# A change to a kernel

A Trainium2 kernel in raw Bass. Each change is traced through the code before it is run; then its result is given, and at the end why.

## The inputs

From the reference program:

~~~python
D_MODEL = 1024
BATCH = 1
SEQ = 2048
DEPTH = 1
DEC_BATCH = 1
DEC_SEQ = 32
PAST_LEN = 1024
CHUNK = 64
PLE_DIM = 256
EPS = 1e-6
N_BRANCH = 3
A_HEAD_DIM = 64
A_HEADS = D_MODEL // 128
A_KV_HEADS = 2
A_WIDTH = A_HEADS * A_HEAD_DIM
A_KV_WIDTH = A_KV_HEADS * A_HEAD_DIM
IDX_HEADS = 4
IDX_DIM = 64
IDX_W_SCALE = (IDX_HEADS * IDX_DIM) ** -0.5
TOPK_MAX = 256
Q_BLOCK = 128
B_WIDTH = D_MODEL // 2
B_GROUPS = 4
B_CHUNK = 128
C_WIDTH = D_MODEL // 2
C_CONV = 31
SPLIT_WIDTHS = (A_WIDTH, A_KV_WIDTH, A_KV_WIDTH, IDX_HEADS * IDX_DIM, IDX_DIM, IDX_HEADS, A_WIDTH,
                2 * B_WIDTH, B_WIDTH, 2 * C_WIDTH, C_WIDTH, N_BRANCH * D_MODEL)
IN_COLS = sum(SPLIT_WIDTHS)
kernel_name = "hybrid_dsa_gmlp_conformer_stream_step"
_drawn_inputs = setup_inputs
def setup_inputs(seed: int = 0) -> dict:
    key = jax.random.key(seed)
    ks = jax.random.split(key, 32)
    f32 = jnp.float32
    def nrm(k, shape, scale):
        return jax.random.normal(k, shape, f32) * scale
    return {
        'x_prompt': nrm(ks[0], (BATCH, SEQ, D_MODEL), 1.0),
        'x_sample': nrm(ks[1], (DEC_BATCH, DEC_SEQ, D_MODEL), 1.0),
        'cache_k': nrm(ks[2], (DEPTH, DEC_BATCH, PAST_LEN, A_KV_HEADS, A_HEAD_DIM), 1.0),
        'cache_v': nrm(ks[3], (DEPTH, DEC_BATCH, PAST_LEN, A_KV_HEADS, A_HEAD_DIM), 1.0),
        'cache_idx_k': nrm(ks[4], (DEPTH, DEC_BATCH, PAST_LEN, IDX_DIM), 1.0),
        'state_conv': nrm(ks[5], (DEPTH, DEC_BATCH, C_CONV - 1, C_WIDTH), 0.5),
        'p_prompt': nrm(ks[6], (DEPTH, BATCH, SEQ, PLE_DIM), 1.0),
        'p_sample': nrm(ks[7], (DEPTH, DEC_BATCH, DEC_SEQ, PLE_DIM), 1.0),
        'norm_g': 1.0 + nrm(ks[8], (DEPTH, D_MODEL), 0.05),
        'w_in': nrm(ks[9], (DEPTH, D_MODEL, IN_COLS), D_MODEL ** -0.5),
        'gmlp_ln_g': 1.0 + nrm(ks[10], (DEPTH, B_WIDTH), 0.05),
        'gmlp_ln_b': nrm(ks[11], (DEPTH, B_WIDTH), 0.02),
        'gmlp_ws': nrm(ks[12], (DEPTH, B_GROUPS, B_CHUNK, B_CHUNK), B_CHUNK ** -0.5),
        'gmlp_bs': 1.0 + nrm(ks[13], (DEPTH, B_GROUPS, B_CHUNK), 0.05),
        'conv_w': nrm(ks[14], (DEPTH, C_CONV, C_WIDTH), C_CONV ** -0.5),
        'conv_b': nrm(ks[15], (DEPTH, C_WIDTH), 0.02),
        'conv_ln_g': 1.0 + nrm(ks[16], (DEPTH, C_WIDTH), 0.05),
        'conv_ln_b': nrm(ks[17], (DEPTH, C_WIDTH), 0.02),
        'w_branch_a': nrm(ks[18], (DEPTH, A_WIDTH, D_MODEL), A_WIDTH ** -0.5),
        'w_branch_b': nrm(ks[19], (DEPTH, B_WIDTH, D_MODEL), B_WIDTH ** -0.5),
        'w_branch_c': nrm(ks[20], (DEPTH, C_WIDTH, D_MODEL), C_WIDTH ** -0.5),
        'w_out': nrm(ks[21], (DEPTH, D_MODEL, D_MODEL), D_MODEL ** -0.5),
        'ple_norm_g': 1.0 + nrm(ks[22], (DEPTH, D_MODEL), 0.05),
        'w_ple_gate': nrm(ks[23], (DEPTH, D_MODEL, D_MODEL), D_MODEL ** -0.5),
        'w_ple': nrm(ks[24], (DEPTH, PLE_DIM, D_MODEL), PLE_DIM ** -0.5),
        'final_norm_g': 1.0 + nrm(ks[25], (D_MODEL,), 0.05),
    }
def setup_inputs(seed=0):
    import zlib
    import numpy as np
    out = dict(_drawn_inputs(seed))
    spreads = {}
    factors = {'gmlp_ln_b': 2.758,
     'gmlp_bs': 6.35,
     'conv_b': 8.0,
     'conv_ln_g': 5.398,
     'conv_ln_b': 26.67,
     'ple_norm_g': 23.915,
     'cache_k': 3.47}
    for name, (base, spread) in spreads.items():
        noise = np.random.default_rng([zlib.crc32(name.encode()), seed]).standard_normal(out[name].shape)
        drawn = base * np.exp(spread * noise) if base else spread * noise
        out[name] = __import__('jax').numpy.asarray(drawn.astype(out[name].dtype))
    for name, factor in factors.items():
        out[name] = (out[name] * factor).astype(out[name].dtype)
    return out
~~~

## The kernel

This version passes the check below. Parts that the changes do not touch are left out, as marked.

~~~python
from contextlib import ExitStack
import numpy as np
import concourse.bass as bass
import concourse.mybir as mybir
from concourse.alu_op_type import AluOpType as ALU
F32 = mybir.dt.float32
F32R = mybir.dt.float32r
BF16 = mybir.dt.bfloat16
I32 = mybir.dt.int32
I16 = mybir.dt.int16
U16 = mybir.dt.uint16
U8 = mybir.dt.uint8
ACT = mybir.ActivationFunctionType
AX = mybir.AxisListType
P = 128
D = 1024
KD = D // P
SEQ, DEC, PAST = 2048, 32, 1024
TILES = SEQ // P + 1
DT = TILES - 1
TOK = SEQ + DEC
SPAN = 416
EPS = 1e-6
HD = 64
HEADS, KVH, IH = 8, 2, 4
# ... lines 26 to 34 left out
SPANS = [(a, SPAN) for a in range(0, TOK, SPAN)]
# ... lines 36 to 42 left out
class Steps:
    def __init__(self, eng, sem):
        self.eng, self.sem, self.base, self.n = eng, sem, 0, 0
    def did(self, ins):
        ins.then_inc(self.sem, 1)
        self.n += 1
    def wait(self):
        self.eng.wait_ge(self.sem, self.base + self.n)
# ... lines 51 to 54 left out
    vec = steps.eng
# ... lines 56 to 66 left out
class Sbuf:
    def __init__(self, nc, at):
        self.nc, self.at = nc, at
    def __call__(self, name, shape, dt=F32):
        size = {F32: 4, F32R: 4, I32: 4, BF16: 2, I16: 2, U16: 2, U8: 1}[dt]
        n = int(np.prod(shape[1:])) * size
        n = (n + 31) // 32 * 32
        t = self.nc.alloc_sbuf_tensor_at(name, shape, dt, offset=self.at)
        self.at += n
        assert self.at <= self.nc.sbuf_usable_end, (name, self.at)
        return t
def f32(ap):
    return ap.bitcast(F32)
def at(t, n=P):
# ... lines 81 to 85 left out
def doubled(eng, dst, src, sem):
    eng.dma_start(dst[0:HD], src).then_inc(sem, 16)
    eng.dma_start(dst[HD:P], src).then_inc(sem, 16)
def stage_constants(c):
    pos, chunk = c.pos, c.chunk
    made, step = c.sem("c_made"), c.sem("c_step")
# ... lines 92 to 101 left out
LEFT = CONV - 1
# ... lines 103 to 105 left out
CW_SPAN = CONVS // 5
# ... lines 107 to 118 left out
HELD = [(0, 2), (2, 5)]
# ... lines 120 to 145 left out
    before = sum(len(scores_in(i, x)) for i in range(FIRST_SCORE[0], j + 1) for x in range(len(SPANS)) if (i, x) < (j, b))
# ... lines 147 to 159 left out
    at = (j - CONV_FROM) * len(SPANS) + b
# ... lines 161 to 163 left out
    at = int(u * UNIT_SPANS)
    return job_us(CONV_FROM + at // len(SPANS), at % len(SPANS))
MASKED = 1e30
PIECE = 512
# ... lines 168 to 180 left out
        self.fills, self.make, self.add = fills, make, add
def stage_select(c):
    nc, sb = c.nc, Sbuf(c.nc, c.after_convolve)
# ... lines 184 to 196 left out
    S = c.sem
# ... lines 198 to 208 left out
    def sync(sp):
# ... lines 210 to 219 left out
        def units(until):
# ... lines 221 to 270 left out
    def vector(vec):
# ... lines 272 to 279 left out
        def prepare(t):
            n = keys_of(t)
            lo = n - PIECE
# ... lines 283 to 295 left out
        def finish(t, threshold, off):
# ... lines 297 to 313 left out
            vec.scalar_tensor_tensor(out=K[:, n - PIECE:n], in0=iota[:], scalar=q_tail[:, edge(t):edge(t) + 1], in1=K[:, n - PIECE:n],
                                     op0=ALU.subtract, op1=ALU.max).then_inc(done[slot[t]], 1)
# ... lines 316 to 359 left out
def stage_gmlp(c):
    nc, sb = c.nc, Sbuf(c.nc, c.after_convolve)
    RING = 4
# ... lines 363 to 378 left out
    S = c.sem
# ... lines 380 to 391 left out
    def sync(sp, rest_of_units):
        c.wait_for_stored(sp, GATED_UNIT_STORED - 1)
        c.wait_for_selected(sp)
        sp.dma_start(w_raw[:], c.I["gmlp_ws"].rearrange("(g i) j -> i g j", g=4)).then_inc(const_full, 16)
        sp.dma_start(bias[:].rearrange("q g i -> q (g i)"),
                     c.I["gmlp_bs"].rearrange("g i -> (g i)").partition_broadcast(P)).then_inc(const_full, 16)
        sp.dma_start(ln_g[:], c.I["gmlp_ln_g"].partition_broadcast(P)).then_inc(const_full, 16)
        sp.dma_start(ln_b[:], c.I["gmlp_ln_b"].partition_broadcast(P)).then_inc(const_full, 16)
# ... lines 400 to 522 left out
        do(vec.scalar_tensor_tensor(out=tmp[:], in0=tmp[:], scalar=0.25, in1=tmp[:], op0=ALU.mult, op1=ALU.mult))
        do(vec.scalar_tensor_tensor(out=var[:], in0=var[:], scalar=1.0 / BW, in1=tmp[:], op0=ALU.mult, op1=ALU.add))
# ... lines 525 to 551 left out
def stage_swish(c):
    nc, sb = c.nc, Sbuf(c.nc, c.after_project)
    X = len(CONV_SPANS)
# ... lines 555 to 557 left out
    sb = Sbuf(nc, c.after_convolve)
# ... lines 559 to 564 left out
    sb = Sbuf(nc, c.after_keys)
    rstd, tmp = (sb(f"w_{n}", [P, CW_SPAN]) for n in ("rstd", "tmp"))
    YS = len(y)
    S = c.sem
# ... lines 569 to 577 left out
    LAST = (X - 1) * CW_SPAN
# ... lines 579 to 583 left out
    def load_gate(sp, x):
# ... lines 585 to 589 left out
        else:
            sp.dma_start(z[:, :, 0:PROMPT_LAST], gates[:, :, LAST:SEQ]).then_inc(z_full, 16)
            sp.dma_start(z[:, :, DEC_LAST:], gates[:, :, SEQ:TOK]).then_inc(z_full, 16)
    def store(sp, x):
# ... lines 594 to 597 left out
        else:
            sp.dma_start(dst[:, :, LAST:SEQ], src[:, :, 0:PROMPT_LAST]).then_inc(y_stored[x % YS], 16)
            sp.dma_start(dst[:, :, SEQ:TOK], src[:, :, DEC_LAST:]).then_inc(y_stored[x % YS], 16)
# ... lines 601 to 621 left out
    def total(pe, bank, values, sem):
        for s in range(4):
            last = pe.matmul(c.psum[:, bank, 0:CW_SPAN], ones[:], values[:, s, :], start=(s == 0), stop=(s == 3))
        last.then_inc(sem, 1)
# ... lines 626 to 653 left out
    def vector(vec):
# ... lines 655 to 658 left out
        def centre(x):
            vec.wait_ge(summed, x + 1)
            mean = c.psum[:, SUM, 0:CW_SPAN].unsqueeze(1).to_broadcast([P, 4, CW_SPAN])
            vec.tensor_tensor(y[x % YS][:], y[x % YS][:], mean, ALU.subtract).then_inc(centred, 1)
# ... lines 663 to 683 left out
        for n, bank in enumerate((5, 7)):
            vec.wait_ge(tail_turned, n + 1)
            vec.tensor_copy(tails[:, :, 2 * n * P:2 * (n + 1) * P].rearrange("q u (s n) -> q s u n", s=2),
                            c.psum[0:LEFT, bank, :].rearrange("q (s u n) -> q s u n", s=2, u=2)).then_inc(tail_copied, 1)
# ... lines 688 to 706 left out
def attend_loads(c):
    NV, HALF = PAST // P + 1, DT // 2
    row = lambda h: Sbuf(c.nc, max(c.after_project, c.scores_at + h * SEQ * 4 + 512 * 4))
# ... lines 710 to 712 left out
    sb = Sbuf(c.nc, c.keys_at)
# ... lines 714 to 720 left out
    def values(sp):
        for g in range(KVH):
            for u in range(2):
                sp.dma_start(c.cache[g][:, :, u, :],
                             c.I["cache_k"].rearrange("(t q g) d -> q t g d", q=P, g=KVH)[:, :, g, :]).then_inc(c.cache_full, 16)
# ... lines 726 to 729 left out
        sp.dma_start(c.vsraw[:, 0:NV - 1, :], c.I["cache_v"].rearrange("(t q g) d -> q t (g d)", q=P, g=KVH)).then_inc(c.vs_full, 16)
        sp.dma_start(c.vsraw[0:DEC, NV - 1, :], c.O["v_sample"].rearrange("(q g) d -> q (g d)", g=KVH)).then_inc(c.vs_full, 16)
    return Operands(keys, values)
def stage_convolve(c):
    nc, sb = c.nc, Sbuf(c.nc, c.after_project)
# ... lines 735 to 737 left out
    zeros, ones = sb("v_zeros", [P, LEFT]), sb("v_ones", [P, LEFT])
# ... lines 739 to 743 left out
    RING = 5
    product = [sb(f"v_product{r}", [P, CW_SPAN]) for r in range(RING)]
# ... lines 746 to 750 left out
    S = c.sem
# ... lines 752 to 759 left out
    def load(sp, u):
# ... lines 761 to 769 left out
        first = x * CW_SPAN - LEFT
# ... lines 771 to 800 left out
    def make(act, u, k):
# ... lines 802 to 814 left out
        if k == 0:
            act.activation(product[n % RING][:], x, ACT.Identity, scale=taps[:, 0:1], bias=taps[:, CONV:CONV + 1]).then_inc(made, 1)
        else:
            act.activation(product[n % RING][:], x, ACT.Identity, scale=taps[:, k:k + 1]).then_inc(made, 1)
    def add(pool, u, k):
# ... lines 820 to 826 left out
        if k in (1, 3):
# ... lines 828 to 830 left out
            pool.tensor_tensor(y[k // 2][:], product[(n - 1) % RING][:], product[n % RING][:], ALU.add).then_inc(added, 1)
        elif k >= 4:
            pool.wait_ge(made, n + 1)
            pool.wait_ge(added, u * ADDED + k - 3)
            pool.tensor_tensor(y[k % 2][:], y[k % 2][:], product[n % RING][:], ALU.add).then_inc(added, 1)
# ... lines 836 to 840 left out
    def load_parameters(sp):
        c.wait_for_early(sp)
        for row, name, n in ((0, "conv_w", CONV), (CONV, "conv_b", 1), (CONV + 1, "conv_ln_g", 1), (CONV + 2, "conv_ln_b", 1)):
            sp.dma_start(par[row:row + n, :], c.I[name]).then_inc(par_full, 16)
        sp.dma_start(state[:], c.I["state_conv"]).then_inc(par_full, 16)
# ... lines 846 to 856 left out
    def fills(pool):
        c.wait_for_early(pool)
        pool.memset(zeros[:], 0.0).then_inc(fills_made, 1)
# ... lines 860 to 863 left out
def stage_trunk(c):
    nc = c.nc
    sb = Sbuf(nc, c.after_hT)
    w_raw = sb("j_w", [P, KD, P])
    w_hi = [sb(f"j_whi{p}", [P, KD, P], F32R) for p in range(2)]
    w_lo = [sb(f"j_wlo{p}", [P, KD, P], F32R) for p in range(2)]
# ... lines 870 to 878 left out
    NS, NAT = PAST + DEC, HD + IH
# ... lines 880 to 884 left out
    S = c.sem
# ... lines 886 to 916 left out
    iqs_ready, product, relu_done, added = (S("i_" + n) for n in ("iqs_ready", "product", "relu_done", "added"))
# ... lines 918 to 924 left out
    IW_GROUPS = [(range(0, 7), 7), (range(7, 14), 5), (range(14, TILES), 6)]
# ... lines 926 to 939 left out
    c.wait_for_early = lambda eng: (eng.wait_ge(product, IH * len(parts(NS))), eng.wait_ge(nat_stored, 32))
# ... lines 941 to 944 left out
    def sync(sp):
        for t in range(TILES):
            if t >= XS:
                sp.wait_ge(normed, t - XS + 1)
            if t == DT:
                sp.dma_start(x_in[t % XS][0:DEC, :], c.I["x_sample"]).then_inc(x_full[t % XS], 16)
            else:
                sp.dma_start(x_in[t % XS][:], c.I["x_prompt"][at(t), :]).then_inc(x_full[t % XS], 16)
            if t == 3:
                sp.dma_start(g_rows[:], c.I["norm_g"].partition_broadcast(P)).then_inc(g_full, 16)
# ... lines 955 to 957 left out
        for u in range(2):
            sp.dma_start(cache[:, :, u, :], c.I["cache_idx_k"].rearrange("(t q) d -> q t d", q=P)).then_inc(cache_full, 16)
# ... lines 960 to 987 left out
        units = select.sync(sp)
# ... lines 989 to 993 left out
    def gpsimd(pool):
        zeros = c.zero[:].unsqueeze(1).to_broadcast([P, KD, P])
        def low(j):
            pool.wait_ge(w_hi_done, j + 1)
            pool.tensor_tensor(w_lo[j % 2][:], w_raw[:], f32(w_hi[j % 2][:]), ALU.subtract).then_inc(w_lo_done, 1)
        for j in range(2):
            pool.wait_ge(w_full, j * 16 + 16)
            pool.tensor_tensor(w_hi[j][:], w_raw[:], zeros, ALU.add).then_inc(w_hi_done, 1)
# ... lines 1002 to 1015 left out
    def scalar(act):
# ... lines 1017 to 1024 left out
        def high(j):
            act.wait_ge(w_full, 16 * j + 16)
            act.wait_ge(bank_full, finished(j - 2))
            act.copy(w_hi[j % 2][:], w_raw[:]).then_inc(w_hi_done, 1)
        def evacuate(j, b):
# ... lines 1030 to 1043 left out
            elif b in (1, 4):
                first, end = HELD[0 if b == 1 else 1]
# ... lines 1046 to 1048 left out
        def relu(n):
# ... lines 1050 to 1052 left out
            act.wait_ge(product, n + 1)
# ... lines 1054 to 1056 left out
        def natural_load(i):
            if i == 0:
                wait_for_stored(act, KV_STORED - 1)
                act.wait_ge(product, len(SCORE_UNITS))
# ... lines 1061 to 1125 left out
    def tensor(pe):
# ... lines 1127 to 1134 left out
        def score(n):
            i, t, x, a, w, h = SCORE_UNITS[n]
            hi, lo = (iks_hi, iks_lo) if t == DT else (ik_hi, ik_lo)
# ... lines 1138 to 1145 left out
            pe.matmul(c.psum[:, 5 + n % 3, 0:w], iqs[i % 2][:, h, :], lo[:, a:a + w], start=False, stop=True).then_inc(product, 1)
        def span(j, b):
# ... lines 1148 to 1161 left out
            bank, p = c.psum[:, bank_of(j, b), 0:SPAN], j % 2
# ... lines 1163 to 1178 left out
        def turn_index_keys(group):
            tiles, bank = IW_GROUPS[group]
# ... lines 1181 to 1214 left out
    def vector(vec):
        steps = Steps(vec, norm_steps)
        def root(tiles):
            cols = slice(tiles.start, tiles.stop)
            vec.wait_ge(squared, tiles.stop)
            steps.did_wait(vec.tensor_scalar(var[:, cols], ssq[:, cols], 1.0 / D, EPS, ALU.mult, ALU.add))
# ... lines 1221 to 1247 left out
        for dst, src in ((slice(0, PAST), cacheT), (slice(PAST, NS), new_ik[:])):
            steps.did_wait(vec.tensor_copy(iks_hi[:, dst], src))
            steps.did_wait(vec.tensor_tensor(iks_lo[:, dst], src, f32(iks_hi[:, dst]), ALU.subtract))
# ... lines 1251 to 1254 left out
        vec.tensor_tensor(ik_lo[:], f32(ik_lo[:]), f32(ik_hi[:]), ALU.subtract).then_inc(ik_ready, 1)
        for g, (tiles, bank) in enumerate(IW_GROUPS):
# ... lines 1257 to 1266 left out
        def split(i):
# ... lines 1268 to 1270 left out
            vec.tensor_tensor(iqs[p][HD:P], iq2[p][HD:P], f32(iqs[p][HD:P]), ALU.subtract).then_inc(iqs_ready, 1)
# ... lines 1272 to 1302 left out
def stage_attend(c):
    nc, sb = c.nc, Sbuf(c.nc, c.first)
    NS, NV = PAST + DEC, PAST // P + 1
    merge_buffers(c)
    QK, PT, PO = 2, (2, 3, 4, 7), (5, 6)
    RING = len(PT)
    k_hi, k_lo, ks_hi, ks_lo = ([sb(f"a_{n}{g}", [P, w], F32R) for g in range(KVH)]
                                for n, w in (("khi", SEQ), ("klo", SEQ), ("kshi", NS), ("kslo", NS)))
    v_p = sb("a_vp", [P, DT, KVH, P], F32R)
    v_s = sb("a_vs", [P, NV, KVH, P], F32R)
    nd = [sb(f"a_nd{p}", [P, SEQ]) for p in range(2)]
    kraw, vraw, vsraw, cache, new_k = c.kraw, c.vraw, c.vsraw, c.cache, c.new_k
    assert sb.at <= c.scores_at
    scores = Sbuf(nc, c.scores_at)
    L = [scores(f"a_l{h}", [P, SEQ]) for h in range(HEADS)]
    second = Sbuf(nc, c.m_o0_at)
    q2 = [b(f"a_q2{p}", [P, HEADS, P]) for p, b in enumerate((sb, second))]
    qs = [b(f"a_qs{p}", [P, HEADS, P], F32R) for p, b in enumerate((sb, second))]
    scale = sb("a_scale", [P, HEADS])
    pT_hi = [sb(f"a_pthi{u}", [P, 512], F32R) for u in range(RING)]
    pT_lo = [sb(f"a_ptlo{u}", [P, 512], F32R) for u in range(RING)]
    za = [sb(f"a_za{p}", [HD, HEADS, P]) for p in range(2)]
    oa = [sb(f"a_oa{p}", [HD, HEADS, P]) for p in range(2)]
    o_low = sb("a_olow", [HD, 512])
    factor = [sb(f"a_factor{g}", [HD, 512]) for g in range(KVH)]
    lows = sb("a_lows", [P, HEADS, 4])
# ... lines 1329 to 1335 stand in the diff
    cache_turned, hi_made = S("a_cache_turned"), S("a_hi_made")
    operands, late_steps, late_ready = S("a_operands"), S("a_late_steps"), S("a_late_ready")
    scale_set = S("a_scale_set")
    nd_full, q_full, za_full, q_scaled, q_hi, q_ready, o_done, stored = (
        [S(f"a_{n}{p}") for p in range(2)] for n in ("nd_full", "q_full", "za_full", "q_scaled", "q_hi", "q_ready", "o_done", "stored"))
    qk_full = S("a_qk_full")
    qk_read = [S(f"a_qk_read{b}") for b in range(QK)]
    po_read = [S(f"a_po_read{g}") for g in range(KVH)]
# ... lines 1344 to 1348 left out
    class Group:
        def __init__(self, n):
            self.n, self.t, self.g = n, n // KVH, n % KVH
            self.m, self.p, self.keys = self.t // 2, self.t % 2, keys_of(self.t)
            self.heads = range(4 * self.g, 4 * self.g + 4)
    groups = [Group(n) for n in range(TILES * KVH)]
    units = ring = keys = 0
    in_slot, weighed_in_slot = [0] * RING, [0] * RING
    for group in groups:
        group.units = []
        for h in group.heads:
            for s, (a, w) in enumerate(parts(group.keys)):
                group.units.append((h, s, a, w, units % QK, units // QK, units))
                units += 1
        group.tiles = []
# ... lines 1364 to 1368 left out
        group.shares = (u, in_slot[u], ring)
        in_slot[u], ring = in_slot[u] + 1, ring + 1
    last_prompt = groups[KVH * DT - 1]
    FREE, AHEAD = 3, 4
    for group in groups:
        group.due, group.exponentials = [[] for _ in group.tiles], [[] for _ in group.tiles]
    for group in groups[1:]:
# ... lines 1376 to 1386 left out
    def in_order(e):
        for unit in groups[0].units:
# ... lines 1389 to 1391 left out
        for group in groups:
# ... lines 1393 to 1407 left out
    def sync(sp):
        def load(t):
# ... lines 1410 to 1413 left out
            if m:
                sp.wait_ge(exp_done, HEADS * (t - 1))
            sp.dma_start(nd[p][:, 0:keys], c.ND_dram[t, :, 0:keys]).then_inc(nd_full[p], 16)
            if m:
                sp.wait_ge(factor_made, KVH * (t - 1))
            sp.dma_start(za[p][:, :, 0:real(t)], by_head(S_ZA)[:, :, at(t)]).then_inc(za_full[p], 16)
        def store(t):
            m, p = t // 2, t % 2
            sp.wait_ge(o_done[p], m * KVH + KVH)
            sp.dma_start(c.B_dram[0].rearrange("s q t -> (s q) t").rearrange("(h d) t -> d h t", d=HD)[:, :, at(t)],
                         oa[p][:, :, 0:real(t)]).then_inc(stored[p], 16)
        for t in range(TILES):
            load(t)
# ... lines 1427 to 1435 stand in the diff
            for k in range(4):
                sp.dma_start(c.m_rows[4 * (x - 1) + k][:], c.m_weight(x, k)).then_inc(c.m_row_full[x], 16)
        store(TILES - 1)
    def gpsimd(pool):
        for h in range(HEADS):
            pool.memset(scale[:, h:h + 1], -(HD ** -0.5) * 2.0 ** (h + 1)).then_inc(scale_set, 1)
        pool.wait_ge(scale_set, HEADS)
        scales = scale[:].unsqueeze(2).to_broadcast([P, HEADS, P])
        zeros = c.zero[:].unsqueeze(1).to_broadcast([P, HEADS, P])
        def split(t):
            m, p = t // 2, t % 2
            pool.wait_ge(q_full[p], m * 32 + 32)
            if t >= 2:
                pool.wait_ge(exp_done, HEADS * (t - 1))
            pool.tensor_tensor(q2[p][:], q2[p][:], scales, ALU.mult).then_inc(q_scaled[p], 1)
            pool.wait_ge(q_scaled[p], m + 1)
            pool.tensor_tensor(qs[p][:], q2[p][:], zeros, ALU.add).then_inc(q_hi[p], 1)
            pool.wait_ge(q_hi[p], m + 1)
            pool.tensor_tensor(qs[p][HD:P], q2[p][HD:P], f32(qs[p][HD:P]), ALU.subtract).then_inc(q_ready[p], 1)
# ... lines 1455 to 1463 left out
        def end(group):
# ... lines 1465 to 1467 left out
            pool.wait_ge(o_done[group.p], group.m * KVH + group.g + 1)
        def late_split(n):
            hi, lo, src, rows = late_splits[n]
            pool.wait_ge(k_full, 128)
            pool.wait_ge(vs_full, 32)
            zero = c.zero[0:rows]
            if len(src.shape) == 3:
                zero = zero.unsqueeze(2)
            pool.tensor_tensor(hi, src, zero.to_broadcast(list(src.shape)), ALU.add).then_inc(late_steps, 1)
            pool.wait_ge(late_steps, n + 1)
            pool.tensor_tensor(lo, src, f32(hi), ALU.subtract).then_inc(late_ready, 1)
            pool.wait_ge(late_ready, n + 1)
        def merge_weights(ks):
# ... lines 1481 to 1489 stand in the diff
        for group in groups:
            if group.n == 4:
                for n in range(len(late_splits)):
                    late_split(n)
            if group.g == 1 and group.t + 2 < TILES:
# ... lines 1495 to 1507 stand in the diff
    cacheT = [c.psum[:, 2 * g:2 * g + 2, :].rearrange("q b n -> q (b n)") for g in range(KVH)]
    splits = [(ks_hi[g][:, 0:PAST], ks_lo[g][:, 0:PAST], cacheT[g], (cache_turned, 1)) for g in range(KVH)]
    splits += [(k_hi[g][:], k_lo[g][:], kraw[g][:], (k_full, 128)) for g in range(KVH)]
    for g in range(KVH):
# ... lines 1512 to 1514 left out
    FIRST_KEYS, FIRST_VALUES = KVH + 1, 2 * KVH + 2
    late_splits = [(ks_hi[g][:, PAST:], ks_lo[g][:, PAST:], new_k[g][:], P) for g in range(KVH)]
    for g in range(KVH):
        for rows, tiles in ((P, slice(0, NV - 1)), (DEC, slice(NV - 1, NV))):
            dst = v_s[0:rows, tiles, g, :]
            late_splits.append((dst[:, :, 0:HD], dst[:, :, HD:P], vsraw[0:rows, tiles, g * HD:(g + 1) * HD], rows))
    def tensor(pe):
        pe.wait_ge(cache_full, 64)
        for g in range(KVH):
# ... lines 1524 to 1526 left out
        def turn(group, x):
            kt, w, u, nu, nk, n, _ = group.tiles[x]
            if x == 0:
                pe.wait_ge(exp_done, HEADS * group.t + 4 * group.g + 4)
            if nu:
                pe.wait_ge(pt_free[u], nu)
            for r, h in enumerate(group.heads):
                last = pe.transpose(c.psum[0:w, PT[u], r * P:(r + 1) * P], L[h][:, kt * P:kt * P + w], c.ident[:])
            last.then_inc(pt_full, 1)
        def share(group):
# ... lines 1537 to 1539 left out
            for r, h in enumerate(group.heads):
# ... lines 1541 to 1549 left out
        def unit(group, unit):
            h, s, a, w, b, nb, n = unit
            hi, lo = (ks_hi[group.g], ks_lo[group.g]) if group.t == DT else (k_hi[group.g], k_lo[group.g])
# ... lines 1553 to 1558 left out
            if nb:
                pe.wait_ge(qk_read[b], nb)
            pe.matmul(c.psum[:, b, 0:w], qs[group.p][:, h, :], hi[:, a:a + w], start=True, stop=False)
            pe.matmul(c.psum[:, b, 0:w], qs[group.p][:, h, :], lo[:, a:a + w], start=False, stop=True).then_inc(qk_full, 1)
# ... lines 1563 to 1580 left out
    def scalar(act):
        for hi, _, src, (sem, n) in splits:
            act.wait_ge(sem, n)
            act.copy(hi, src).then_inc(hi_made, 1)
        def head(group, h):
            n = group.keys
            for b, nb in {unit[4]: unit[5] for unit in group.units if unit[0] == h}.items():
                act.wait_ge(qk_read[b], nb + 1)
# ... lines 1589 to 1597 left out
        def shared(group):
            u, nu, n = group.shares
            act.wait_ge(pt_full, n + 1)
            if group.t:
                act.wait_ge(o_done[1 - group.p], KVH * ((group.t + 1) // 2) - (KVH - 1 - group.g))
# ... lines 1603 to 1610 left out
    def vector(vec):
        steps = Steps(vec, own_steps)
        do = steps.did_wait
        def split(n):
            hi, lo, src, _ = splits[n]
            vec.wait_ge(hi_made, n + 1)
            vec.tensor_tensor(lo, src, f32(hi), ALU.subtract).then_inc(operands, 1)
        for n in range(FIRST_KEYS):
            split(n)
        def unit(group, unit):
# ... lines 1621 to 1625 left out
            if s:
                _, _, _, _, previous, uses, _ = group.units[(h - 4 * group.g) * len(parts(group.keys)) + s - 1]
                vec.wait_ge(qk_read[previous], uses + 1)
            vec.wait_ge(qk_full, n + 1)
            vec.sem_inc(mark, 1)
            vec.tensor_tensor_reduce(out=L[h][:, a:a + w], in0=c.psum[:, b, 0:w], in1=nd[group.p][:, a:a + w],
                                     scale=2.0 ** -(h + 1), scalar=lows[:, h, s - 1:s] if s else HIGHEST, op0=ALU.add, op1=ALU.min,
                                     accum_out=lows[:, h, s:s + 1]).then_inc(qk_read[b], 1)
        def start(group):
# ... lines 1635 to 1637 left out
            vec.wait_ge(exp_done, HEADS * group.t + 4 * group.g + 4)
            if group.t:
                u, nu, n = groups[group.n - KVH].shares
                vec.wait_ge(pt_full, n + 1)
            vec.reciprocal(rs[:, 4 * group.g:4 * group.g + 4], sums[:, 4 * group.g:4 * group.g + 4]).then_inc(rs_ready, 1)
        def low(group, x):
# ... lines 1644 to 1647 left out
            vec.tensor_tensor(pT_lo[u][0:w, :], c.psum[0:w, PT[u], :], f32(pT_hi[u][0:w, :]), ALU.subtract
# ... lines 1649 to 1660 left out
    def wait_for_bank(eng, n):
        if n < QK:
            eng.wait_ge(qk_read[n], len(range(n, units, QK)))
# ... lines 1664 to 1670 left out
MERGED = [(span, b) for span in range(len(SPANS)) for b in (1, 2, 0)]
def merge_buffers(c):
    nc, sb = c.nc, Sbuf(c.nc, c.first)
    c.m_weights = [(sb(f"m_whi{x}", [P, 4, D], F32R), sb(f"m_wlo{x}", [P, 4, D], F32R)) for x in range(3)]
    c.m_after_weights = sb.at
    o = Sbuf(nc, c.scores_at - 3 * 4 * SPAN * 4)
    c.m_o0_at = o.at
    c.m_o_hi, c.m_o_lo = [o("m_ohi0", [P, 4, SPAN], F32R)], [o("m_olo0", [P, 4, SPAN], F32R)]
    c.m_o_raw = [o("m_oraw0", [P, 4, SPAN])]
    assert o.at <= c.scores_at
# ... lines 1681 to 1687 stand in the diff
    c.m_weight = lambda x, k: c.I["w_branch_" + "abc"[MERGED[x][1]]][k * P:(k + 1) * P, :]
    c.m_o_rows = lambda s: c.B_dram[MERGED[s][1], :, :, MERGED[s][0] * SPAN:(MERGED[s][0] + 1) * SPAN].rearrange("s q t -> q s t")
def split_input(c, pool, s):
    u, zeros = s % 2, c.zero[:].unsqueeze(1).to_broadcast([P, 4, SPAN])
    pool.wait_ge(c.m_o_full[u], 16 * (s // 2 + 1))
    pool.tensor_tensor(c.m_o_hi[u][:], c.m_o_raw[u][:], zeros, ALU.add).then_inc(c.m_o_hi_done, 1)
    pool.wait_ge(c.m_o_hi_done, s + 1)
    pool.tensor_tensor(c.m_o_lo[u][:], c.m_o_raw[u][:], f32(c.m_o_hi[u][:]), ALU.subtract).then_inc(c.m_o_lo_done, 1)
def stage_merge(c):
    nc = c.nc
    sb = Sbuf(nc, c.m_after_weights)
# ... lines 1699 to 1707 left out
    sb = Sbuf(nc, c.m_after_rows)
# ... lines 1709 to 1712 left out
    S = c.sem
    STEPS, LAST = len(MERGED), len(MERGED) - 1
    g_full = [S(f"m_g_full{x}") for x in range(4)]
    product, gated, added, stored = S("m_product"), S("m_gated"), S("m_added"), S("m_stored")
    hi_done, lo_done = S("m_w_hi"), S("m_w_lo")
    c.w_out_full, c.w_out_hi, c.w_out_lo = [S(f"m_w_out_full{k}") for k in range(KD)], S("m_w_out_hi"), S("m_w_out_lo")
    cols = lambda s: slice(MERGED[s][0] * SPAN, (MERGED[s][0] + 1) * SPAN)
# ... lines 1720 to 1722 left out
    def sync(sp):
        attended(sp)
        for s, (span, b) in enumerate(MERGED):
# ... lines 1726 to 1734 left out
    def gpsimd(pool):
        attended(pool)
        for s in range(1, STEPS):
            if s >= 2:
                pool.wait_ge(product, 8 * (s - 1))
            split_input(c, pool, s)
    def tensor(pe):
        for s in range(STEPS):
            x, u = s % 3, s % 2
            if s == 0:
                pe.wait_ge(c.m_first_lo, 4)
# ... lines 1746 to 1748 left out
            w_hi, w_lo = weights[x]
            for n in range(8):
# ... lines 1751 to 1754 left out
                for k in range(4):
                    for q, (wt, o) in enumerate(((w_hi, o_hi), (w_hi, o_lo), (w_lo, o_hi))):
                        last = pe.matmul(c.psum[:, n, 0:SPAN], wt[:, k, n * P:(n + 1) * P], o[u][:, k, :],
                                         start=(k == 0 and q == 0), stop=(k == 3 and q == 2))
                last.then_inc(product, 1)
    def scalar(act):
        attended(act)
        act.wait_ge(c.m_first_lo, 4)
        for x in (1, 2):
            act.wait_ge(c.m_row_full[x], 64)
            for k in range(4):
                act.copy(weights[x][0][:, k, :], rows[4 * (x - 1) + k][:]).then_inc(hi_done, 1)
        for k in range(KD):
            act.wait_ge(lo_done, k + 1)
            act.dma_start(rows[k][:], c.I["w_out"][k * P:(k + 1) * P, :]).then_inc(c.w_out_full[k], 16)
        for span in range(len(SPANS)):
            if span == len(SPANS) - 1:
                c.split_w_out(act, product)
            act.wait_ge(added, 16 * (span + 1))
            act.dma_start(c.M_dram[:, :, span * SPAN:(span + 1) * SPAN].rearrange("s q t -> q s t"), merged[:]).then_inc(stored, 16)
    def vector(vec):
        for x in (1, 2):
            for k in range(4):
                vec.wait_ge(hi_done, 4 * (x - 1) + k + 1)
                vec.tensor_tensor(weights[x][1][:, k, :], rows[4 * (x - 1) + k][:], f32(weights[x][0][:, k, :]), ALU.subtract
                                  ).then_inc(lo_done, 1)
# ... lines 1781 to 1786 stand in the diff
                dst = merged[:, n, :] if x == 0 else tmp[n % 2][:, :]
                if x == 0:
                    vec.wait_ge(stored, 16 * span)
                else:
                    vec.wait_ge(added, 16 * span + 8 * (x - 1) + n)
                vec.tensor_tensor(dst, c.psum[:, n, 0:SPAN], gate[n // 2][:, n % 2, :], ALU.mult).then_inc(gated, 1)
# ... lines 1793 to 1800 stand in the diff
    return Programs(sync=sync, scalar=scalar, vector=vector, tensor=tensor, gpsimd=gpsimd)
def stage_finish(c):
    nc = c.nc
    KP = 2
    rows = c.m_rows
    wide = lambda at, name, dt=F32R: Sbuf(nc, at)(name, [P, KD, D], dt)
    wo_hi, wo_lo, wg_hi = wide(c.first, "f_wohi"), wide(c.first + KD * D * 4, "f_wolo"), wide(c.first + 2 * KD * D * 4, "f_wghi")
    sb = Sbuf(nc, c.m_o1_at)
    wg_lo = [sb(f"f_wglo{k}", [P, D], F32R) for k in range(4)]
# ... lines 1810 to 1812 left out
    sb = Sbuf(nc, c.m_merged_at)
    wp_hi, wp_lo = (sb(f"f_{n}", [P, KP, D], F32R) for n in ("wphi", "wplo"))
    assert sb.at <= c.m_after_tmp
    ple_g = Sbuf(nc, c.m_after_tmp)("f_pleg", [P, D])
    assert c.m_after_tmp + 4 * D <= c.m_o0_at
    sb = Sbuf(nc, c.m_o0_at)
    wg_lo += [sb(f"f_wglo{k}", [P, D], F32R) for k in range(4, KD)]
    assert sb.at <= c.scores_at
    sb = Sbuf(nc, c.m_gates_at)
    h_hi = sb("f_hhi", [P, KD, P], F32R)
    h_lo = sb("f_hlo", [P, KD, P], F32R)
    xn = sb("f_xn", [P, D])
    p_hi = sb("f_phi", [P, KP, P], F32R)
    assert sb.at <= c.m_after_gates
    sb = Sbuf(nc, c.m_after_gates)
    m_raw = sb("f_mraw", [P, KD, P])
    m_hi = sb("f_mhi", [P, KD, P], F32R)
    m_lo = sb("f_mlo", [P, KD, P], F32R)
    x = [sb("f_x0", [P, D]), None]
# ... lines 1832 to 1835 left out
    sb = Sbuf(nc, c.scores_at + 3 * D * 4)
    y = [sb(f"f_y{p}", [P, D]) for p in range(2)]
    fin_g = sb("f_fing", [P, D])
    x[1] = sb("f_x1", [P, D])
    sig = sb("f_sig", [P, D])
    assert sb.at <= c.m_after_rows
    S = c.sem
# ... lines 1843 to 1845 left out
    m_full, m_hi_done, m_lo_done = S("f_m_full"), S("f_m_hi"), S("f_m_lo")
    x_full = [S(f"f_x_full{p}") for p in range(2)]
    p_full = [S(f"f_p_full{p}") for p in range(2)]
    out_product, added, squared, normed, x_turned, h_hi_done, h_lo_done, p_turned = (
        S("f_" + n) for n in ("out_product", "added", "squared", "normed", "x_turned", "h_hi", "h_lo", "p_turned"))
# ... lines 1851 to 1855 left out
    b_out, b_turn, b_gate, b_ple = 0, 2, 4, 6
    xT = pair(b_turn).rearrange("q (k n) -> q k n", k=KD)
    pT = pair(b_turn)[:, 0:KP * P].rearrange("q (k n) -> q k n", k=KP)
    WEIGHTS = [(c.I["w_ple_gate"][k * P:(k + 1) * P, :], wg_hi[:, k, :], wg_lo[k][:], rows[k % RAWS]) for k in range(KD)]
    WEIGHTS += [(c.I["w_ple"][k * P:(k + 1) * P, :], wp_hi[:, k, :], wp_lo[:, k, :], rows[KD % RAWS + k]) for k in range(KP)]
    def split_w_out(act, product):
        act.wait_ge(product, 8 * (len(MERGED) - 3) + 8)
        for k in range(KD):
            act.wait_ge(c.w_out_full[k], 16)
            act.copy(wo_hi[:, k, :], rows[k][:]).then_inc(c.w_out_hi, 1)
        for n in range(RAWS):
            act.wait_ge(c.w_out_lo, n + 1)
            act.dma_start(WEIGHTS[n][3][:], WEIGHTS[n][0]).then_inc(w_full[n], 16)
    def low_of_w_out(vec, k, product):
        vec.wait_ge(c.w_out_hi, k + 1)
# ... lines 1871 to 1876 stand in the diff
    def low(vec, n):
        vec.wait_ge(w_hi_done, n + 1)
        vec.tensor_tensor(WEIGHTS[n][2], WEIGHTS[n][3][:], f32(WEIGHTS[n][1]), ALU.subtract).then_inc(w_lo_done, 1)
    def early(sp):
        sp.dma_start(ple_g[:], c.I["ple_norm_g"].partition_broadcast(P)).then_inc(pleg_full, 16)
        c.merged_stored(sp, 0)
        load(sp, 0)
    def load(sp, t):
# ... lines 1885 to 1887 left out
        if t:
            sp.wait_ge(m_lo_done, t)
        sp.dma_start(m_raw[:, :, 0:r], c.M_dram[:, :, at(t)].rearrange("s q t -> q s t")).then_inc(m_full, 16)
        if t == 1:
            sp.wait_ge(c.w_out_lo, KD)
# ... lines 1893 to 1895 left out
        sp.dma_start(x[p][0:r, :], c.I["x_" + n][rows_of, :]).then_inc(x_full[p], 16)
        sp.dma_start(pl[p][0:r, :], c.I["p_" + n][rows_of, :]).then_inc(p_full[p], 16)
    def sync(sp):
        early(sp)
        load(sp, 1)
        c.merged_stored(sp)
# ... lines 1902 to 1911 stand in the diff
                                         start=(k == 0 and q == 0), stop=(k == ks - 1 and q == 2))
            return last
        def out(t):
            pe.wait_ge(m_lo_done, t + 1)
# ... lines 1916 to 1924 stand in the diff
            p, m = t % 2, t // 2
            pe.wait_ge(normed, t + 1)
            if t:
                pe.wait_ge(p_lo_done, t)
            else:
                c.merged_gated(pe)
            for k in range(KD):
# ... lines 1932 to 1942 left out
            else:
                pe.wait_ge(w_lo_done, KD)
            three(b_gate, h_hi, h_lo, wg_hi, wg_lo, KD).then_inc(gate_product, 1)
# ... lines 1946 to 1948 left out
            else:
                pe.wait_ge(w_lo_done, len(WEIGHTS))
            three(b_ple, p_hi, p_lo, wp_hi, wp_lo, KP).then_inc(ple_product, 1)
    def gpsimd(pool):
# ... lines 1953 to 1962 stand in the diff
            act.wait_ge(added, t + 1)
            if t >= 2:
                act.wait_ge(summed, t - 1)
            act.activation(sig[:], x[p][:], ACT.Square, accum_out=ssq[:, 0:1]).then_inc(squared, 1)
# ... lines 1967 to 1981 left out
        act.wait_ge(c.w_out_lo, KD)
# ... lines 1983 to 1987 left out
        act.dma_start(fin_g[:], c.I["final_norm_g"].partition_broadcast(P)).then_inc(fing_full, 16)
        for t in range(TILES):
# ... lines 1990 to 1992 left out
            act.copy(h_hi[:], xT).then_inc(h_hi_done, 1)
# ... lines 1994 to 2010 left out
    def vector(vec):
# ... lines 2012 to 2016 left out
        def add(t):
            p = t % 2
            vec.wait_ge(out_product, t + 1)
            vec.wait_ge(x_full[p], (t // 2) * 16 + 16)
            vec.tensor_tensor(x[p][:], x[p][:], pair(b_out), ALU.add).then_inc(added, 1)
# ... lines 2022 to 2047 left out
        for t in range(TILES):
            vec.wait_ge(h_hi_done, t + 1)
            vec.tensor_tensor(h_lo[:], xT, f32(h_hi[:]), ALU.subtract).then_inc(h_lo_done, 1)
# ... lines 2051 to 2055 left out
            vec.tensor_tensor(p_lo[:], pT, f32(p_hi[:]), ALU.subtract).then_inc(p_lo_done, 1)
# ... lines 2057 to 2074 left out
OUTPUTS = [("y_prompt", (1, SEQ, D)), ("y_sample", (1, DEC, D)),
           ("k_prompt", (1, 1, SEQ, KVH, HD)), ("v_prompt", (1, 1, SEQ, KVH, HD)),
           ("ik_prompt", (1, 1, SEQ, HD)), ("conv_prompt", (1, 1, CONV - 1, CW)),
           ("k_sample", (1, 1, DEC, KVH, HD)), ("v_sample", (1, 1, DEC, KVH, HD)),
           ("ik_sample", (1, 1, DEC, HD)), ("conv_sample", (1, 1, CONV - 1, CW)),
           ("gmlp_sample", (1, 1, DEC, BW))]
def build(nc, I, O, stages=None):
    with ExitStack() as ctx:
        c = Shared()
        c.nc, c.I, c.O = nc, I, O
        c.lasting_sem = lambda name: ctx.enter_context(nc.semaphore(name))
        passing, held = ExitStack(), []
        def sem(name):
            held.append(passing.enter_context(nc.semaphore(name)))
            return held[-1]
# ... lines 2090 to 2095 left out
        c.sem, c.release_semaphores = sem, release_semaphores
        c.psum = ctx.enter_context(nc.psum_tensor("psum", [P, 8, 512], F32))
        sb = Sbuf(nc, (nc.sbuf_base + 31) // 32 * 32)
        c.ident = sb("ident", [P, P])
        c.zero = sb("zero", [P, 1])
# ... lines 2101 to 2104 left out
        c.ident_ready = c.lasting_sem("ident_ready")
        c.aw = sb("aw", [P, TILES, IH])
        c.sg = sb("sg", [P, TILES, IH])
        c.qpos = sb("qpos", [P, TILES])
        c.lim = sb("lim", [P, TILES])
# ... lines 2110 to 2120 stand in the diff
        c.B_dram = nc.dram_tensor("B_dram", [3, 4, P, TOK], F32).ap()
        c.SC_dram = nc.dram_tensor("SC_dram", [TILES, P, SEQ], F32).ap()
        c.T_dram = nc.dram_tensor("T_dram", [SLOTS, P, TOK], F32).ap()
        identity_step = c.lasting_sem("identity_step")
        parts = [s(c) for s in (stages or STAGES)]
# ... lines 2126 to 2132 left out
        def _(pool):
            pool.memset(c.zero[:], 0.0).then_inc(identity_step, 1)
# ... lines 2135 to 2158 left out
def kernel(**inputs):
# ... lines 2160 to 2162 left out
    arrays, I, O = {}, {}, {}
    for name, value in inputs.items():
        a = np.ascontiguousarray(value)
        arrays[f"in_{name}"] = a = a.reshape(-1, a.shape[-1])
        I[name] = nc.dram_tensor(f"in_{name}", a.shape, F32, kind="ExternalInput").ap()
    for name, shape in OUTPUTS:
        O[name] = nc.dram_tensor(f"out_{name}", (int(np.prod(shape[:-1])), shape[-1]), F32,
# ... lines 2170 to 2173 left out
~~~

## The check

Each version is built for the chip and then run in the instruction-level simulator with its race detector on. The run must end, and the outputs must be finite and agree with the reference within bounds. A version can fail by a data race, a semaphore race, a deadlock, NaN or inf, wrong values, a read of memory that it has not written, or a refusal by the build. The simulator fills memory that was never written with NaN and refuses most reads of bytes that still belong to an earlier tile. The race detector takes semaphore waits and drains, with what follows from them, as order. Queue order serves between TensorE's matmuls and transposes, except in the row-tile case below; on another engine it does not order a compute instruction's write after an earlier compute instruction's read, whatever the distance. It also counts as data races, when nothing orders them, two engines on one PSUM bank and 32-partition quadrant, reads included; two matmuls from different row tiles of one tiling mode into one bank and quadrant; and two Pool instructions in which different Q7 cores both read or both write the same 16 partitions, the cores being counted from each operand's start partition. A wait on an engine's compute instruction covers its earlier compute instructions. Most reads of SBUF or PSUM bytes last written under another tensor's name are refused, padding included.

## Change 1, to the kernel above

~~~diff
--- before.py
+++ after.py
@@ -1329,7 +1329,8 @@
     sums = sb("a_sums", [P, HEADS])
     rs = sb("a_rs", [P, HEADS])
     assert sb.at <= c.m_o0_at
-    first_rows = Sbuf(nc, c.first + 2 * KVH * (SEQ + NS) * 4)("m_firstrows", [P, 4, D])
+    first_rows = [Sbuf(nc, where)(f"m_firstrows{x}", [P, 2, D]) for x, where in enumerate((
+        c.first + 2 * KVH * (SEQ + NS) * 4 + (DT + NV) * KVH * P * 4 + SEQ * 4, c.first + 2 * KVH * (SEQ + NS) * 4))]
     S = c.sem
     own_steps = S("a_steps")
     k_full, v_full, cache_full, vs_full = c.k_full, c.v_full, c.cache_full, c.vs_full
@@ -1427,9 +1428,12 @@
             if t >= 2:
                 store(t - 2)
         sp.dma_start(c.m_o_raw[0][:], c.m_o_rows(0)).then_inc(c.m_o_full[0], 16)
+        weight = c.I["w_branch_" + "abc"[MERGED[0][1]]].rearrange("(k q) n -> q k n", q=P)
+        sp.wait_ge(qk_read[last_prompt.units[-1][4]], last_prompt.units[-1][5] + 1)
+        sp.dma_start(first_rows[0][:], weight[:, 0:2]).then_inc(c.m_first_full[0], 16)
         _, _, u, _, nk, _, _ = last_prompt.tiles[-1]
         sp.wait_ge(pv_used[u], nk + 1)
-        sp.dma_start(first_rows[:], c.I["w_branch_" + "abc"[MERGED[0][1]]].rearrange("(k q) n -> q k n", q=P)).then_inc(c.m_row_full[0], 16)
+        sp.dma_start(first_rows[1][:], weight[:, 2:4]).then_inc(c.m_first_full[1], 16)
         store(TILES - 2)
         sp.wait_ge(pt_full, groups[KVH * DT].tiles[-1][5] + 1)
         for x in (1, 2):
@@ -1481,9 +1485,11 @@
             hi, lo = c.m_weights[0]
             zero = c.zero[:].to_broadcast([P, D])
             for k in ks:
-                pool.tensor_tensor(hi[:, k, :], first_rows[:, k, :], zero, ALU.add).then_inc(c.m_first_hi, 1)
+                row = first_rows[k // 2][:, k % 2, :]
+                pool.wait_ge(c.m_first_full[k // 2], 16)
+                pool.tensor_tensor(hi[:, k, :], row, zero, ALU.add).then_inc(c.m_first_hi, 1)
                 pool.wait_ge(c.m_first_hi, k + 1)
-                pool.tensor_tensor(lo[:, k, :], first_rows[:, k, :], f32(hi[:, k, :]), ALU.subtract).then_inc(c.m_first_lo, 1)
+                pool.tensor_tensor(lo[:, k, :], row, f32(hi[:, k, :]), ALU.subtract).then_inc(c.m_first_lo, 1)
                 pool.wait_ge(c.m_first_lo, k + 1)
         split(0)
         split(1)
@@ -1495,13 +1501,12 @@
                 split(group.t + 2)
             if group.n:
                 end(groups[group.n - 1])
-            if group.n == KVH * DT:
+            if group is last_prompt:
                 pool.wait_ge(qk_full, last_prompt.units[-1][6] + 1)
                 split_input(c, pool, 0)
                 pool.wait_ge(c.m_o_lo_done, 1)
-                pool.wait_ge(c.m_row_full[0], 16)
                 merge_weights(range(2))
-            if group.n == KVH * DT + 1:
+            if group.n == KVH * DT:
                 merge_weights(range(2, 4))
             gate(group)
         end(groups[-1])
@@ -1681,7 +1686,8 @@
     rows = Sbuf(nc, c.scores_at)
     c.m_rows = [rows(f"m_row{r}", [P, D]) for r in range(KD)]
     c.m_after_rows = rows.at
-    c.m_row_full = [c.sem(f"m_row_full{x}") for x in range(3)]
+    c.m_first_full = [c.sem(f"m_first_full{x}") for x in range(2)]
+    c.m_row_full = [None] + [c.sem(f"m_row_full{x}") for x in (1, 2)]
     c.m_first_hi, c.m_first_lo = c.sem("m_first_hi"), c.sem("m_first_lo")
     c.m_o_full = [c.sem(f"m_o_full{u}") for u in range(2)]
     c.m_o_hi_done, c.m_o_lo_done = c.sem("m_o_hi_done"), c.sem("m_o_lo_done")
@@ -1781,6 +1787,8 @@
         for s, (span, b) in enumerate(MERGED):
             x = s % 3
             for n in range(8):
+                if s == LAST:
+                    c.low_of_w_out(vec, n, product)
                 vec.wait_ge(product, 8 * s + n + 1)
                 if n % 2 == 0:
                     vec.wait_ge(g_full[n // 2], 16 * (s + 1))
@@ -1793,8 +1801,6 @@
                 if x:
                     vec.wait_ge(gated, 8 * s + n + 1)
                     vec.tensor_tensor(merged[:, n, :], merged[:, n, :], dst, ALU.add).then_inc(added, 1)
-                if s == LAST:
-                    c.low_of_w_out(vec, n, product)
     c.merged_stored = lambda eng, span=len(SPANS) - 1: eng.wait_ge(stored, 16 * (span + 1))
     c.merged_products = lambda eng, s=LAST: eng.wait_ge(product, 8 * s + 8)
     c.merged_gated = lambda eng, n=8: eng.wait_ge(gated, 8 * LAST + n)
@@ -1871,6 +1877,8 @@
         vec.wait_ge(product, 8 * (len(MERGED) - 2) + 8)
         vec.tensor_tensor(wo_lo[:, k, :], rows[k][:], f32(wo_hi[:, k, :]), ALU.subtract).then_inc(c.w_out_lo, 1)
     c.split_w_out, c.low_of_w_out = split_w_out, low_of_w_out
+    def halves(t):
+        return (h_hi, h_lo) if t == 1 else (m_hi, m_lo)
     def high(act, n):
         act.wait_ge(w_full[n % RAWS], 16 * (n // RAWS + 1))
         act.copy(WEIGHTS[n][1], WEIGHTS[n][3][:]).then_inc(w_hi_done, 1)
@@ -1902,10 +1910,12 @@
         for t in range(2, TILES):
             load(sp, t)
     def tensor(pe):
-        def three(bank, lhs_hi, lhs_lo, w_hi, w_lo, ks):
+        def three(bank, lhs_hi, lhs_lo, w_hi, w_lo, ks, row_ready=None):
             for half in range(2):
                 cols = slice(half * 512, half * 512 + 512)
                 for k in range(ks):
+                    if row_ready and half == 0:
+                        pe.wait_ge(row_ready, k + 1)
                     for q, (a, w) in enumerate(((lhs_hi, w_hi), (lhs_lo, w_hi), (lhs_hi, w_lo))):
                         rhs = w[k][:, cols] if isinstance(w, list) else w[:, k, cols]
                         last = pe.matmul(pair(bank)[:, cols], a[:, k, :], rhs,
@@ -1916,9 +1926,9 @@
             if t:
                 pe.wait_ge(added, t)
             else:
-                pe.wait_ge(c.w_out_lo, KD)
                 c.merged_gated(pe, 2)
-            three(b_out, m_hi, m_lo, wo_hi, wo_lo, KD).then_inc(out_product, 1)
+            hi, lo = halves(t)
+            three(b_out, hi, lo, wo_hi, wo_lo, KD, None if t else c.w_out_lo).then_inc(out_product, 1)
         out(0)
         out(1)
         for t in range(TILES):
@@ -1953,10 +1963,14 @@
         zeros = c.zero[:].unsqueeze(1).to_broadcast([P, KD, P])
         for t in range(TILES):
             pool.wait_ge(m_full, t * 16 + 16)
-            pool.wait_ge(out_product, t)
-            pool.tensor_tensor(m_hi[:], m_raw[:], zeros, ALU.add).then_inc(m_hi_done, 1)
+            if t == 1:
+                c.merged_gated(pool)
+            else:
+                pool.wait_ge(out_product, t)
+            hi, lo = halves(t)
+            pool.tensor_tensor(hi[:], m_raw[:], zeros, ALU.add).then_inc(m_hi_done, 1)
             pool.wait_ge(m_hi_done, t + 1)
-            pool.tensor_tensor(m_lo[:], m_raw[:], f32(m_hi[:]), ALU.subtract).then_inc(m_lo_done, 1)
+            pool.tensor_tensor(lo[:], m_raw[:], f32(hi[:]), ALU.subtract).then_inc(m_lo_done, 1)
     def scalar(act):
         def square(t):
             p = t % 2
@@ -2110,11 +2124,11 @@
         c.parT = sb("parT", [P, 4, CONV + 3])
         c.tailsT = sb("tailsT", [P, 4, 2, LEFT])
         c.pos, c.chunk = sb("c_pos", [P, TILES], I32), sb("c_chunk", [P, TILES], I32)
-        c.first = sb.at
+        c.first = sb.at = (sb.at + 127) // 128 * 128
         c.hT_hi = sb("hT_hi", [P, KD, TOK], F32R)
         c.hT_lo = sb("hT_lo", [P, KD, TOK], F32R)
         c.after_hT = sb.at
-        c.scores_at = nc.sbuf_usable_end // 32 * 32 - HEADS * SEQ * 4
+        c.scores_at = nc.sbuf_usable_end // 256 * 256 - HEADS * SEQ * 4
         c.Y_dram = nc.dram_tensor("Y_dram", [4, P, CONVS], F32).ap()
         c.ND_dram = nc.dram_tensor("ND_dram", [TILES, P, SEQ], F32).ap()
         c.M_dram = nc.dram_tensor("M_dram", [KD, P, TOK], F32).ap()
~~~

### Trace

1. The hunks in order.
(a) `first_rows` becomes two `[P, 2, D]` tensors at two offsets from `c.first`.
(b) `sync` of attend: two DMAs, two semaphores `m_first_full`, and a new wait on `qk_read`.
(c) `merge_weights` reads the half tensors and waits for each.
(d) Pool does `split_input` and weights 0, 1 at group 31, and weights 2, 3 at group 32 (before: 32 and 33).
(e) `m_row_full[0]` goes and `m_first_full` comes.
(f) `low_of_w_out` moves ahead of the gating in the last merge step.
(g) `halves(t)`: tile 1 uses `h_hi, h_lo`.
(h) `three` waits row by row on `w_out_lo`.
(i) Pool in finish waits on `gated` for tile 1.
(j) `c.first` is rounded to 128 and `c.scores_at` to 256.

2. Addresses of (a), relative to `c.first`. The four key operands take 4·8192 + 4·4224 = 49664. `v_p` covers 49664..66048, `v_s` (9·1024) 66048..75264, `nd[0]` 75264..83456, `nd[1]` 83456..91648. The first offset is 49664 + 25·1024 + 8192 = 83456, exactly `nd[1]`, and 2·1024·4 = 8192 bytes fill it. The second is the first half of `v_p`.

3. Is `nd[1]` still wanted when the first DMA lands? Tile 15 has p = 1 and is its last user; tile 16 has p = 0. The readers are the Vector `tensor_tensor_reduce` instructions, which increment `qk_read[b]`. `sp.wait_ge(qk_read[last_prompt.units[-1][4]], last_prompt.units[-1][5] + 1)` names the last unit of group 31, and a wait on an engine's compute instruction covers its earlier compute instructions. The fill of `nd[1]` landed before those reads. The semaphore is incremented by Vector's compute instructions alone, so different increments cannot meet the wait. Closed.

4. The second DMA writes 49664..57856 after `pv_used[u] >= nk + 1` for the last prompt tile, so the PE reads of `v_p` are over. `v_s`, which tile 16 needs, begins at 66048. The view `weight[:, 2:4]` is [128, 2, 1024], as is the destination. Each half is wholly written and read under its own name.

5. Pool at group 31 writes `m_weights[0]`, bytes 0..32768, which are `k_hi` and `k_lo`. Tile 16 uses `ks_hi`, `ks_lo`, from 32768 on. The last readers of `k_hi`/`k_lo` are group 31's units, and `pool.wait_ge(qk_full, last_prompt.units[-1][6] + 1)` stands before. `split_input` writes `m_o_hi` (6656 bytes) and `m_o_lo` from `m_o0_at`, over `q2[1]` and `qs[1]` (8192 bytes). `qs[1]` is last read by the same units, so the same wait covers it. `q2[1]` is read by Pool alone, before `q_ready`; PE waits for the queries and `qk_full` brings the order back. `m_o_raw` starts at 13312, clear of both.

6. Can Pool at group 31 block something it needs itself? It waits for three things before `gate(31)`.
First, `qk_full` of group 31's units: these scores must precede the group's own softmax, so they cannot need its gate. The schedule lines 1376 to 1386 are left out, but Pool has already done `gate(30)` and `end(30)`.
Second, `m_o_full[0]`: SP must pass `load(16)`, with `factor_made >= 30` met by the gates of groups 0..29, and `store(14)`, with `o_done[0] >= 7*2+2 = 16`, met by `end(29)` in iteration 30.
Third, `m_first_full[0]`: issued after `qk_read` of group 31, before SP's `pv_used` wait. No cycle.
At group 32, `end(31)` comes first, and the second DMA needs only group 31's value products, which follow once `gate(31)` has run. No cycle there.

7. Who overwrites the new halves? 83456..91648 lies in `m_wlo2` (81920..98304) and 49664..57856 in `m_wlo1`. Vector writes those low parts in merge only after `hi_done`, and Scalar passes `c.m_first_lo >= 4` before its copies. Pool's fourth low part is its last read of either half. Ordered.

8. Change (e): uses of `m_row_full` in the printed code are x = 1 and 2 only. `[None] + [...]` keeps the indices. Net one semaphore more; the total cannot be formed.

9. Change (f). STEPS = 15, LAST = 14. `low_of_w_out(vec, n, product)` waits `w_out_hi >= n+1` and product >= 8·13 + 8 = 112. At s = 14, n = 0 Vector has gated all of step 13, so 112 is already met. `w_out_hi` comes from `split_w_out`, where Scalar waits for product >= 104 and `w_out_full`, after `added >= 64`. None of it needs step 14's gating. `wo_lo` lies at 32768..65536, `m_weights[1]`, used by step 13 at the latest; step 14 uses `m_weights[2]` at 65536. Safe and live.

10. Change (h). In half 0, `pe.wait_ge(row_ready, k + 1)` precedes the use of row k for k = 0, 4, 7 alike. `w_out_lo` k+1 implies `w_out_hi` k+1, so both halves of the row exist. Half 1 follows a wait for 8. `c.merged_gated(pe, 2)` holds banks 0 and 1 back until Vector has read them; Vector's remaining reads are in banks 2 to 7. No bank conflict.

11. Changes (g) and (i). `h_hi`, `h_lo` lie over the gate buffers (4·3328 = 13312 bytes). Vector is their printed reader, and `c.merged_gated(pool)` is `gated >= 120`, the last one. `m_raw` is refilled for tile 1 after `m_lo_done >= 1`; Pool waits `m_full >= 32`. `m_hi` of tile 0 is untouched by tile 1, and at t = 2 `out_product >= 2` covers both products. `out(1)` waits `m_lo_done >= 2` and reads the same pair through `halves(1)`.

12. Could Scalar's `act.copy(h_hi[:], xT)` for tile 0 land while `out(1)` reads `h_hi`? Its waits (1990 to 1992) are left out, but it reads `xT`, which PE transposes after `out(1)` in program order. The Trainium skill's TensorE page says matmuls start and complete in program order, so a completed transpose covers `out(1)`. Vector's `h_lo` write follows `h_hi_done`. Closed.

13. Space, (j): at most 96 + 224 = 320 bytes lost between `first` and `scores_at`. Attend needs 91648 + 8192 + 32 + 16384 + 8192 + 8192 + 2048 + 4096 + 128 + 64 = 138976 below `m_o0_at`. Finish needs 98304 + 19968 + 13312 + 3328 + 4096 = 139008 there, if the left-out merge buffers are as named. Adding 19968 + 65536 gives 224512 above `first`. Printed constants come to 3008: 227520 against 229376, the 224 KiB of a partition. The slack is 1856 less `sbuf_base` and lines 2101 to 2104, not printed. The limit `sbuf_usable_end` is not printed either, so the fit is likely but not provable. A lower `scores_at` only helps the asserts at the top.

14. Weighing. No race, cycle or stale read follows from the printed lines. The riskiest new access is Pool's write of tile 1 into `h_hi`, closed by `c.merged_gated(pool)` before and by the PE order of `out(1)` and the transposes after; next is the DMA into `nd[1]`, closed by the `qk_read` wait. What remains open is the lost 320 bytes. The forecast is a pass.

Verdict before the run: it passes the check (chance of passing: 86 in 100).

### Result

The version passed the check. It also gave the right result on a Trainium2 chip.

## Why change 1 passed

A near version failed with a semaphore race:

~~~text
SemaphoreRace: SP (I-1202) increments semaphore 235:m_row_full0 from 16 to 32 and is not ordered after Pool (I-3950)'s wait for it >= 16, which can be met by SP (I-1200) (incremented it to 16) and also by this update: on hardware the wait may pass after either.
~~~

From that version to this one:

~~~diff
--- before.py
+++ after.py
@@ -1431,8 +1431,8 @@
         weight = c.I["w_branch_" + "abc"[MERGED[0][1]]].rearrange("(k q) n -> q k n", q=P)
         sp.wait_ge(qk_read[last_prompt.units[-1][4]], last_prompt.units[-1][5] + 1)
-        sp.dma_start(first_rows[0][:], weight[:, 0:2]).then_inc(c.m_row_full[0], 16)
+        sp.dma_start(first_rows[0][:], weight[:, 0:2]).then_inc(c.m_first_full[0], 16)
         _, _, u, _, nk, _, _ = last_prompt.tiles[-1]
         sp.wait_ge(pv_used[u], nk + 1)
-        sp.dma_start(first_rows[1][:], weight[:, 2:4]).then_inc(c.m_row_full[0], 16)
+        sp.dma_start(first_rows[1][:], weight[:, 2:4]).then_inc(c.m_first_full[1], 16)
         store(TILES - 2)
         sp.wait_ge(pt_full, groups[KVH * DT].tiles[-1][5] + 1)
@@ -1487,5 +1487,5 @@
             for k in ks:
                 row = first_rows[k // 2][:, k % 2, :]
-                pool.wait_ge(c.m_row_full[0], 16 * (k // 2 + 1))
+                pool.wait_ge(c.m_first_full[k // 2], 16)
                 pool.tensor_tensor(hi[:, k, :], row, zero, ALU.add).then_inc(c.m_first_hi, 1)
                 pool.wait_ge(c.m_first_hi, k + 1)
@@ -1687,5 +1687,6 @@
     c.m_rows = [rows(f"m_row{r}", [P, D]) for r in range(KD)]
     c.m_after_rows = rows.at
-    c.m_row_full = [c.sem(f"m_row_full{x}") for x in range(3)]
+    c.m_first_full = [c.sem(f"m_first_full{x}") for x in range(2)]
+    c.m_row_full = [None] + [c.sem(f"m_row_full{x}") for x in (1, 2)]
     c.m_first_hi, c.m_first_lo = c.sem("m_first_hi"), c.sem("m_first_lo")
     c.m_o_full = [c.sem(f"m_o_full{u}") for u in range(2)]
~~~

The easiest place to break was the split row load. SP issues two DMAs for Pool: the first after `qk_read`, the second after `pv_used`. Neither SP wait depends on Pool having passed its wait for the first.

In the near version both DMAs incremented `m_row_full[0]`, and Pool waited for 16, then 32. The message names that pair: I-1202 raises the semaphore from 16 to 32 unordered after I-3950's wait for >= 16, which I-1200 was meant to meet.

Here each DMA has its own semaphore: `.then_inc(c.m_first_full[0], 16)` and `.then_inc(c.m_first_full[1], 16)`, and Pool waits with `pool.wait_ge(c.m_first_full[k // 2], 16)`. Each semaphore is raised once, from 0 to 16, so only its own load can meet a wait.

The message gives the checker's rule. The Trainium skill's DMA page gives the hardware reason: engines of one DMA finish independently, so two DMAs in flight on one semaphore can fill each other's count. It asks for one semaphore per in-flight slot. The kernel before the change had one DMA of all four rows on `m_row_full[0]` and one wait for 16, so the race did not arise.

The memory is free as well: the `qk_read` wait protects `nd[1]`, the `pv_used` wait `v_p`.

The trace in hindsight. The forecast was right. Steps 3, 4 and 6 decided most of it: the two destinations are free, and no wait closes a cycle. One clause of step 6 is false: it has group 31's value products follow once `gate(31)` has run. Pool's waits for the first load stand before `gate(31)`, so if the products needed that gate, `pv_used` would order the second DMA after those waits, and the message says that it is not ordered. The conclusion of step 6, no cycle, stands. The main gap is an omission: step 6 used `m_first_full[0]` only for liveness, and step 8 only checked the indices and counted semaphores, so neither asked which increments could meet Pool's two waits. Step 3 asked that of `qk_read` alone. Step 12 rested on left-out waits before `act.copy(h_hi[:], xT)`, step 6 partly on unprinted scheduling lines, and step 13 on an unprinted `sbuf_usable_end` and merge buffers. The result settles that the layout fits and that this build raises no race or deadlock; the right result on the chip is evidence for that run.

To carry over. When one DMA is split into two that a consumer awaits separately, check that each has its own semaphore, or that the second is issued only after the first has completed or the consumer's wait for it has passed.
